# A change to a kernel

A Trainium2 kernel in Tile for eight cores. Each change is traced through the code before it is run; then its result is given, and at the end why.

## The inputs

From the reference program:

~~~python
D_MODEL = 1024
BATCH = 1
SEQ = 512
DEPTH = 2
D_MIX = D_MODEL
D_A = D_MIX // 2
N_HEADS_A = 8
HEAD_DIM_A = D_A // N_HEADS_A
CHUNK = 128
D_B = D_MIX - D_A
N_GROUPS_B = 8
HYENA_ORDER = 2
N_PROJ_B = HYENA_ORDER + 1
SHORT_K = 3
IN_COLS = 2 * D_A + N_PROJ_B * D_B
FILTER_EMB = 33
FILTER_BANDS = (FILTER_EMB - 1) // 2
FILTER_WIDTH = 64
FILTER_OUT_SCALE = 0.1
DECAY_TARGET = 1e-2
FAST_DECAY_PCT = 0.3
SLOW_DECAY_PCT = 1.5
MAX_DECAY = math.log(DECAY_TARGET) / FAST_DECAY_PCT
MIN_DECAY = math.log(DECAY_TARGET) / SLOW_DECAY_PCT
D_FF = 2816
HALF_STEP = 0.5
RMS_EPS = 1e-6
LN_EPS = 1e-5
kernel_name = 'hybrid_gmlp_hyena_macaron_encoder'
_drawn_inputs = setup_float32
def setup_float32(seed: int = 0) -> dict:
    key = jax.random.key(0)
    ks = iter(jax.random.split(key, 40))
    def nrm(shape, scale):
        return jax.random.normal(next(ks), shape, jnp.float32) * scale
    def gain(shape):
        return 1.0 + nrm(shape, 0.05)
    L = DEPTH
    return {
        'x': nrm((BATCH, SEQ, D_MODEL), 1.0),
        'ffn1_pre_g': gain((L, D_MODEL)),
        'ffn1_w_gate': nrm((L, D_MODEL, D_FF), D_MODEL ** -0.5),
        'ffn1_w_up': nrm((L, D_MODEL, D_FF), D_MODEL ** -0.5),
        'ffn1_w_down': nrm((L, D_FF, D_MODEL), D_FF ** -0.5),
        'ffn1_post_g': gain((L, D_MODEL)),
        'mix_pre_g': gain((L, D_MODEL)),
        'mix_w_in': nrm((L, D_MODEL, IN_COLS), D_MODEL ** -0.5),
        'gmlp_ln_g': gain((L, D_A)),
        'gmlp_ln_b': nrm((L, D_A), 0.02),
        'gmlp_w_s': nrm((L, N_HEADS_A, CHUNK, CHUNK), CHUNK ** -0.5),
        'gmlp_b_s': gain((L, N_HEADS_A, CHUNK)),
        'hy_conv_w': nrm((L, SHORT_K, N_PROJ_B * D_B), SHORT_K ** -0.5),
        'hy_conv_b': nrm((L, N_PROJ_B * D_B), 0.02),
        'hy_filt_w1': nrm((L, FILTER_EMB, FILTER_WIDTH), FILTER_EMB ** -0.5),
        'hy_filt_b1': nrm((L, FILTER_WIDTH), 0.1),
        'hy_filt_w2': nrm((L, FILTER_WIDTH, FILTER_WIDTH), FILTER_WIDTH ** -0.5),
        'hy_filt_b2': nrm((L, FILTER_WIDTH), 0.1),
        'hy_filt_w3': nrm((L, FILTER_WIDTH, FILTER_WIDTH), FILTER_WIDTH ** -0.5),
        'hy_filt_b3': nrm((L, FILTER_WIDTH), 0.1),
        'hy_filt_freq': gain((L, FILTER_WIDTH)),
        'hy_filt_w_out': nrm((L, FILTER_WIDTH, HYENA_ORDER * 2 * D_B), FILTER_OUT_SCALE * FILTER_WIDTH ** -0.5),
        'hy_skip': nrm((L, HYENA_ORDER, D_B), 0.5),
        'mix_w_out': nrm((L, D_MIX, D_MODEL), D_MIX ** -0.5),
        'mix_post_g': gain((L, D_MODEL)),
        'ffn2_pre_g': gain((L, D_MODEL)),
        'ffn2_w_gate': nrm((L, D_MODEL, D_FF), D_MODEL ** -0.5),
        'ffn2_w_up': nrm((L, D_MODEL, D_FF), D_MODEL ** -0.5),
        'ffn2_w_down': nrm((L, D_FF, D_MODEL), D_FF ** -0.5),
        'ffn2_post_g': gain((L, D_MODEL)),
    }
def setup_float32(seed=0):
    import zlib
    import numpy as np
    out = dict(_drawn_inputs(seed))
    spreads = {}
    factors = {'gmlp_ln_b': 4.33}
    for name, (base, spread) in spreads.items():
        noise = np.random.default_rng([zlib.crc32(name.encode()), seed]).standard_normal(out[name].shape)
        drawn = base * np.exp(spread * noise) if base else spread * noise
        out[name] = __import__('jax').numpy.asarray(drawn.astype(out[name].dtype))
    for name, factor in factors.items():
        out[name] = (out[name] * factor).astype(out[name].dtype)
    return out
def setup_inputs():
    return {k: jnp.asarray(v).astype(jnp.bfloat16) for k, v in setup_float32(0).items()}
~~~

## The kernel

This version passes the check below. Parts that the changes do not touch are left out, as marked.

~~~python
import math
import ml_dtypes
import numpy as np
import concourse.bass as bass
from concourse import mybir
BF = mybir.dt.bfloat16
F32 = mybir.dt.float32
ALU = mybir.AluOpType
ACTF = mybir.ActivationFunctionType
AX = mybir.AxisListType
GROUPS = [list(range(8))]
ALL8 = ("core_a", "core_b", "hbm")
L = 2
KM = [128, 128, 96]
TWO_PI = 2.0 * math.pi
MAGIC = 1.5 * 2.0**23
def input_shard_spec():
    col = (None, None, ALL8)
    return {
        "ffn1_w_gate": col, "ffn1_w_up": col, "ffn1_w_down": (None, ALL8, None),
        "ffn2_w_gate": col, "ffn2_w_up": col, "ffn2_w_down": (None, ALL8, None),
        "gmlp_ln_g": (None, ALL8), "gmlp_ln_b": (None, ALL8),
        "gmlp_w_s": (None, ALL8, None, None), "gmlp_b_s": (None, ALL8, None),
        "hy_skip": (None, None, ALL8),
    }
# ... lines 26 to 50 left out
def kq(j):
    return (j % 4) * 2 + j // 4
def weave(gen, points, hooks=None, finish=True):
    hooks = {} if hooks is None else hooks
    for i, p in enumerate(points):
        f = (lambda: next(gen, None)) if i + 1 < len(points) or not finish else (lambda: run(gen))
        hooks.setdefault(p, []).append(f)
    return hooks
def run(gen):
    for _ in gen:
        pass
class K:
    def __init__(self, tc, ins, outs):
        self.tc, self.nc, self.ins, self.out = tc, tc.nc, ins, outs[0]
        self.gates = {}
    def dep(self, later, earlier):
        self.tc.add_manual_dep(
            later.ins, earlier.ins.name,
            mybir.DependencyInfo(mybir.DependencyClass.Sync, mybir.DependencyReason.DATA),
            reason="pace",
        )
    def mm_tile(self, shape, dt=F32):
        return self.ps.tile(shape, dt, tag="mm", bufs=4, name="mmps")
    def warm(self, n, tag="wm"):
        ps = self.ps.tile([128, 512], F32, tag=tag, bufs=4 if tag == "mm" else 1, name="wm")
        for _ in range(n):
            self.nc.tensor.matmul(ps[:], lhsT=self.zeros[:, 0:128], rhs=self.zeros[:], start=True, stop=True)
    def load(self, dst, src, after=None):
        d = self.nc.sync.dma_start(out=dst, in_=src)
        if after is not None:
            self.dep(d, after)
        return d
    def table(self, func):
        t = self.sm.tile([128, 1], F32, tag="tab", bufs=1, name="tab")
        self.nc.scalar.activation(out=t[:], in_=self.mhalf, func=func, scale=-1.0)
    def ffn_weights(self, pre, l):
        p = self.wp
        wg = p.tile([128, 8, 352], BF, name=f"{pre}g{l}")
        wu = p.tile([128, 8, 352], BF, name=f"{pre}u{l}")
        wd = p.tile([128, 3, 1024], BF, name=f"{pre}d{l}")
        return wg, wu, wd
    def load_gu(self, pre, l, w, after=None, half=None, pieces=None):
        pieces = range(4) if half is None and pieces is None else pieces if half is None else (2 * half, 2 * half + 1)
        for i in pieces:
            k = i // 2 * 4
            dst, nm = ((w[0], "_w_gate"), (w[1], "_w_up"))[i % 2]
            src = self.ins[pre + nm][l].rearrange("(k p) n -> p k n", p=128)
            self.load(dst[:, k:k + 4, :], src[:, k:k + 4], after)
    def load_dn(self, pre, l, w, after=None):
        src = self.ins[pre + "_w_down"][l]
        self.load(w[2][:, 0:2, :], src[0:256, :].rearrange("(k p) n -> p k n", p=128), after)
        self.load(w[2][0:96, 2, :], src[256:352, :], after)
    def load_win(self, l, after=None):
        src = self.ins["mix_w_in"][l].rearrange("(k p) (b c) -> b p k c", p=128, c=512)
        for i, b in enumerate((2, 3, 0, 4, 1)):
            self.load(self.win[l][:, :, i], src[b][:, :, bass.ds(self.pid * 64, 64)], after)
    def load_wout(self, l, after=None):
        src = self.ins["mix_w_out"][l]
        self.load(self.wout[l][0:64, :], src[bass.ds(self.pid * 64, 64), :], after)
        self.load(self.wout[l][64:128, :], src[bass.ds(self.pid * 64 + 512, 64), :], after)
    def rsqrt(self, v, tag):
        r = self.sm.tile([128, 1], F32, tag=tag, bufs=2, name=tag)
        self.nc.gpsimd.tensor_tensor(out=r[:], in0=v, in1=self.mhalf, op=ALU.pow)
        return r
    def scaled(self, x, r2):
        h = self.sm.tile([128, 256], BF, tag="h", bufs=2, name="h")
        self.nc.vector.tensor_scalar(out=h[:], in0=x[:], scalar1=r2[:], scalar2=None, op0=ALU.mult)
        return h
    def send_h(self, half, h, pre_idx):
        nc, tc = self.nc, self.tc
        tp = [self.ps.tile([128, 128], BF, tag="bt", bufs=2, name="tp") for _ in range(2)]
        for u in range(2):
            nc.tensor.transpose(tp[u][:], h[:, u * 128:(u + 1) * 128], self.ident)
        hT = [self.sm.tile([128, 32, 4], BF, tag=f"hT{u}", bufs=2, name="hT") for u in range(2)]
        ev = self.ev[half]
        with tc.collective(replica_groups=GROUPS, shared_outs=[e[:] for e in ev], sems=2, stream=f"ag{half}") as cc:
            for u in range(2):
                g = self.cv[:, pre_idx * 8:(pre_idx + 1) * 8].rearrange("d (q u) -> d u q", u=2)[:, u, :]
                ev_done = nc.vector.tensor_tensor(
                    out=hT[u][:].rearrange("d x q -> d q x"), in0=tp[u][:].rearrange("d (q x) -> d q x", q=4),
                    in1=g.unsqueeze(2).broadcast_to([128, 4, 32]), op=ALU.mult,
                )
# ... lines 133 to 137 left out
    def norm_local(self, half):
        nc = self.nc
        xt, h0 = self.xt[half], self.h0[half]
        p = self.sm.tile([128, 2, 2], F32, tag="np", bufs=2, name="np")
        dg, tail = [], []
        def inv(t):
            v = self.sm.tile([128, 1], F32, tag=f"nv{t}", bufs=1, name="nv")
            nc.scalar.activation(out=v[:], in_=p[:, t, 0:1], func=ACTF.Sqrt, bias=p[:, t, 1:2])
            return v
        for t in range(2):
            for c in range(2):
                xs = xt[:, t, c * 512:(c + 1) * 512]
                acc = p[:, t, c:c + 1]
                if c == 1:
                    junk = self.sm.tile([128, 512], F32, tag="fa", bufs=1, name="fa")
                    nc.vector.scalar_tensor_tensor(out=junk[:], in0=xs, scalar=1.0 / 1024, in1=xs, op0=ALU.mult,
                                                   op1=ALU.mult, accum_out=acc)
                else:
                    junk = self.sm.tile([128, 512], BF, tag="junkN", bufs=2, name="junkN")
# ... lines 157 to 162 left out
        for t in range(2 * half):
            v = self.sm.tile([128, 1], F32, tag="nv", bufs=2, name="nv")
# ... lines 165 to 168 left out
        for t in range(2):
            d = self.sm.tile([128, 128], BF, tag="nd", bufs=2, name="nd")
# ... lines 171 to 198 left out
    def own_norm(self):
        nc = self.nc
        st = self.sm.tile([128, 2], F32, tag="st0", bufs=1, name="st0")
        for half in range(2):
            nc.vector.tensor_copy(self.x[half][:], self.xb[half][:])
        yield
        for half in range(2):
            junk = self.sm.tile([128, 256], BF, tag="junkA2", bufs=2, name="junkA2")
            nc.scalar.activation(out=junk[:], in_=self.xb[half][:], func=ACTF.Square, accum_out=st[:, half:half + 1])
        yield
        pm = self.ps.tile([128, 4], F32, tag="bt", bufs=2, name="pm")
        nc.tensor.matmul(pm[:, 0:2], lhsT=self.blk, rhs=st[:], start=True, stop=True)
        for half in range(2):
            nc.vector.tensor_scalar(out=self.msx[half][:], in0=pm[:, half:half + 1], scalar1=1e-6, scalar2=None, op0=ALU.add)
    def exchange(self, half, part):
        tc = self.tc
        rv = self.rv[half]
        with tc.collective(replica_groups=GROUPS, shared_outs=[r[:] for r in rv], sems=2, stream=f"rs{half}") as cc:
            for c in range(2):
                n = cc.remote_dma_broadcast_einops(
                    rv[c][:], part[c][:].rearrange("p q t n -> p (q t) n"), remote_sem=cc.sems[c],
                    rearrange="R (S p) f n -> S (f p) R n")
            for c in range(2):
                cc.wait_inc(cc.sems[c], n, acquire=[rv[c][:]])
    def sum_pe(self, rv, tag):
        s = self.mm_tile([128, 128]) if tag == "mm" else self.ps.tile([128, 128], F32, tag="bs", bufs=1, name="s")
        for r in range(8):
            self.summed = self.nc.tensor.matmul(s[:], lhsT=self.ident, rhs=rv[:, r, :], start=(r == 0), stop=(r == 7))
        return s
    def boundary(self, half, kind, l, pre_idx, fast=False, defer=False, late=True, root=False, table=None):
# ... lines 229 to 232 left out
        sx = self.sm.tile([128, 2, 2], F32, tag="sx", bufs=2, name="sx")
        sg = self.sm.tile([128, 256], F32, tag="sg", bufs=2, name="sg")
        junk = lambda t, dt: self.sm.tile([128, 128], dt, tag=t, bufs=2, name=t)
        cs = [slice(0, 128), slice(128, 256)]
        def square(c, s):
            nc.scalar.activation(out=junk("junkA", BF)[:], in_=s[:], func=ACTF.Square, accum_out=st[:, c:c + 1])
        def gained(c, s):
            nc.vector.scalar_tensor_tensor(out=sg[:, cs[c]], in0=s[:], scalar=scale, in1=self.post[kind][:, l, cs[c]],
                                           op0=ALU.mult, op1=ALU.mult)
        def cross(c):
            if pre_idx is not None:
                nc.scalar.activation(out=junk("junkA", BF)[:], in_=sg[:, cs[c]], func=ACTF.Square,
                                     accum_out=sx[:, 1, c:c + 1])
                nc.vector.scalar_tensor_tensor(out=junk("junkV", F32)[:], in0=sg[:, cs[c]], scalar=2.0, in1=x[:, cs[c]],
                                               op0=ALU.mult, op1=ALU.mult, accum_out=sx[:, 0, c:c + 1])
# ... lines 248 to 257 left out
        else:
            s0 = self.sm.tile([128, 128], F32, tag="trs", bufs=2, name="trs")
# ... lines 260 to 269 left out
        pm = self.ps.tile([128, 4], F32, tag="bt", bufs=2, name="pm")
        if root:
            for i, c in enumerate((2, 0, 1)):
                nc.tensor.matmul(pm[:, 0:1], lhsT=self.blk, rhs=st[:, c:c + 1], start=(i == 0), stop=(i == 2))
            r = self.sm.tile([128, 1], F32, tag="r1", bufs=2, name="r1")
# ... lines 275 to 278 left out
        else:
            nc.tensor.matmul(pm[:, 0:3], lhsT=self.blk, rhs=st[:], start=True, stop=True)
            v1 = self.sm.tile([128, 1], F32, tag="v1", bufs=2, name="v1")
            nc.vector.tensor_reduce(out=v1[:], in_=pm[:, 0:3], axis=AX.X, op=ALU.add)
            r = self.rsqrt(v1[:], "r1")
        if pre_idx is None:
            if not root:
                yield
            xo = self.sm.tile([128, 256], BF, tag="h", bufs=2, name="xo")
# ... lines 288 to 292 left out
        pm2 = self.ps.tile([128, 4], F32, tag="bt", bufs=2, name="pm2")
        nc.tensor.matmul(pm2[:], lhsT=self.blk, rhs=sx[:].rearrange("p k c -> p (k c)"), start=True, stop=True)
        cx = self.sm.tile([128, 2], F32, tag="cx", bufs=2, name="cx")
# ... lines 296 to 300 left out
        t1 = self.sm.tile([128, 1], F32, tag="t1", bufs=2, name="t1")
        nc.vector.tensor_scalar(out=t1[:], in0=cx[:, 1:2], scalar1=r[:], scalar2=cx[:, 0:1], op0=ALU.mult, op1=ALU.add)
        v2 = self.sm.tile([128, 1], F32, tag="v2", bufs=2, name="v2")
# ... lines 304 to 312 left out
    def send_unscaled(self, half, pre_idx, sg, r, cx):
        nc, tc = self.nc, self.tc
        x = self.x[half]
        h = self.sm.tile([128, 256], BF, tag="h", bufs=2, name="h")
# ... lines 317 to 321 left out
        t1 = self.sm.tile([128, 1], F32, tag="t1", bufs=2, name="t1")
        nc.vector.tensor_scalar(out=t1[:], in0=cx[:, 1:2], scalar1=r[:], scalar2=cx[:, 0:1], op0=ALU.mult, op1=ALU.add)
        v2 = self.sm.tile([128, 1], F32, tag="v2", bufs=2, name="v2")
# ... lines 325 to 327 left out
        d2 = self.sm.tile([32, 32], F32, tag="d2", bufs=2, name="d2")
# ... lines 329 to 333 left out
        mine = self.sm.tile([128, 32], F32, tag="rmine", bufs=2, name="rmine")
        nc.scalar.copy(out=mine[:], in_=pr[:])
        R = self.R
# ... lines 337 to 339 left out
    def send_out(self, half, xo):
        tc, nc = self.tc, self.nc
        ev = self.xt[half][:].rearrange("p t (r n) -> p (t r) n", r=4)
        pieces = [slice(i, i + 32) for i in range(0, 128, 32)]
        with tc.collective(replica_groups=GROUPS, shared_outs=[ev[c] for c in pieces], sems=4, stream=f"ag{half}") as cc:
            for i, c in enumerate(pieces):
                n = cc.remote_dma_broadcast_einops(ev[c], xo[c], remote_sem=cc.sems[i], repeat="R p f -> S p R f")
            for i, c in enumerate(pieces):
                cc.wait_inc(cc.sems[i], n, acquire=[ev[c]])
    def store_out(self, half, after=None):
        nc, ev = self.nc, self.xt[half][:].rearrange("p t (r n) -> p (t r) n", r=4)
        dst = self.out[0, half * 256:(half + 1) * 256, :].rearrange("(r s) (q n) -> q s r n", r=8, q=4)
        for q in range(4):
            eng = nc.sync if q % 2 == 0 or half == 0 else nc.scalar
            d = eng.dma_start(out=dst[q], in_=ev[q * 32:q * 32 + 32])
            if after is not None:
                self.dep(d, after)
    def tok(self, half, j):
        return self.ev[half][j // 4][:].rearrange("p r (x q) -> p (r x) q", q=4)[:, :, j % 4]
    def hview(self, half, j, first):
        src = self.h0[half][:, j, :] if first else self.tok(half, j)
        return src.rearrange("p (r t x) -> p t r x", r=8, t=2)
    def ffn_half(self, w, half, kind, l, hooks, R=None):
# ... lines 363 to 368 left out
        aT = self.sm.tile([128, 3, 256], BF, tag=f"aT{half}", bufs=1, name="aT")
        point = 0
        def at():
            nonlocal point
            self.last = mm
            for f in hooks.get(point, ()):
                f()
            point += 1
        for m in range(3):
            M = KM[m]
            for i, wt in enumerate((wg, wu)):
# ... lines 380 to 387 left out
                if i == 0:
                    sil = self.sm.tile([128, 256], BF, tag="sil", bufs=3, name="sil")
                    pre = ps
                    if R is not None:
                        pre = self.sm.tile([128, 256], F32, tag="gpre", bufs=2, name="gpre")
# ... lines 393 to 402 left out
        def down(ps, k, i, qs):
            K = KM[k]
            nc.tensor.matmul(ps, lhsT=aT[:K, k, (i % 2) * 128:(i % 2) * 128 + 128], rhs=self.cols(wd[:K, k, :], i // 2)[:, qs],
                             start=(k == 0), stop=(k == 2))
# ... lines 407 to 428 left out
    def part_tiles(self, half):
        return [self.sm.tile([128, 4, 2, 128], BF, tag=f"part{half}{c}", bufs=1, name="part") for c in range(2)]
    def cols(self, w, c):
        return w.rearrange("k (q c n) -> k c q n", q=4, c=2)[:, c]
    def put_part(self, part, ps, i, act=(0,)):
        o = part[i // 2][:, :, i % 2, :]
        src = ps[:].rearrange("p (a n) -> p a n", a=4)
        if i in act:
            self.nc.scalar.copy(out=o, in_=src)
        else:
            self.nc.vector.tensor_copy(o, src)
    def in_a(self, l, half):
        nc, w = self.nc, self.win[l]
        ps = self.mm_tile([128, 256])
        for j in range(8):
            nc.tensor.matmul(ps[:], lhsT=w[:, kq(j), 0:2, :],
                             rhs=self.tok(half, j), start=(j == 0), stop=(j == 7))
        nc.vector.tensor_copy(self.p01[:, 1 + half * 256:1 + (half + 1) * 256], ps[:])
    def in_v(self, l, half):
        nc, w = self.nc, self.win[l]
        ps = self.mm_tile([128, 2, 64])
        for t in range(2):
            for j in range(8):
                nc.tensor.matmul(ps[:, t, :], lhsT=self.tok(half, j)[:, t * 128:(t + 1) * 128],
                                 rhs=w[:, kq(j), 4, :], start=(j == 0), stop=(j == 7))
        return ps
    def gelu_v(self, half, ps):
        self.nc.scalar.activation(out=self.vg[half][:], in_=ps[:], func=ACTF.Gelu)
    def stats_v(self, half):
        nc, tc = self.nc, self.tc
        vg = self.vg[half]
        vst = self.sm.tile([128, 4], F32, tag=f"vst{half}", bufs=1, name="vst")
        nc.vector.tensor_reduce(out=vst[:, 0:2], in_=vg[:], axis=AX.X, op=ALU.add)
        sq = self.sm.tile([128, 2, 64], F32, tag="vsq", bufs=2, name="vsq")
        nc.vector.tensor_tensor(out=sq[:], in0=vg[:], in1=vg[:], op=ALU.mult)
        nc.vector.tensor_reduce(out=vst[:, 2:4], in_=sq[:], axis=AX.X, op=ALU.add)
        va = self.vall[half]
        with tc.collective(replica_groups=GROUPS, shared_outs=[va[:]], sems=1, stream=f"st{half}") as cc:
            n = cc.remote_dma_broadcast_einops(va[:], vst[:], remote_sem=cc.sems[0], repeat="R p f -> S p R f")
            cc.wait_inc(cc.sems[0], n, acquire=[va[:]])
    def in_b(self, l, half):
        nc, w = self.nc, self.win[l]
        ps = self.mm_tile([128, 256])
        for j in range(8):
            mm = nc.tensor.matmul(ps[:], lhsT=w[:, kq(j), 2:4, :],
                                  rhs=self.tok(half, j), start=(j == 0), stop=(j == 7))
        nc.scalar.copy(out=self.p2[64:128, 1 + half * 256:1 + (half + 1) * 256], in_=ps[64:128, :])
        nc.scalar.activation(out=self.ug[:, half * 256:(half + 1) * 256], in_=ps[0:64, :], func=ACTF.Gelu)
        self.gates[("in", l, half)] = mm
    def conv01(self, l, lo, hi):
        nc = self.nc
        ps = self.mm_tile([128, hi - lo, 128])
        for n in range(lo, hi):
            for k in range(3):
                nc.tensor.matmul(ps[:, n - lo, :], lhsT=self.p01[:, n * 128 + k:n * 128 + k + 128],
                                 rhs=self.dg[:, l * 3 + k, :], start=(k == 0), stop=(k == 2))
        for c in (slice(0, 64), slice(64, 128)):
            nc.vector.tensor_tensor(out=self.zc[:, lo:hi, c], in0=ps[:, :, c],
                                    in1=self.cb[:, l:l + 1, c].broadcast_to([128, hi - lo, 64]), op=ALU.add)
    def conv2(self, l, half):
        nc = self.nc
        hs = slice(64, 128)
        lo, hi = (0, 255) if half == 0 else (255, 512)
        ps = self.mm_tile([128, 512])
        for k in range(3):
            nc.tensor.matmul(ps[:, 0:hi - lo], lhsT=self.dg[hs, 6 + l * 3 + k, :], rhs=self.p2[hs, lo + k:hi + k],
                             start=(k == 0), stop=(k == 2))
        nc.scalar.activation(out=self.p2c[hs, lo:hi], in_=ps[hs, 0:hi - lo], func=ACTF.Identity,
                             bias=self.cv[hs, 60 + l:61 + l])
    def gmlp_norm(self, half):
        nc = self.nc
        tl = lambda n, w: self.sm.tile([128, w], F32, tag=n, bufs=2, name=n)
# ... lines 501 to 513 left out
        vn = self.sm.tile([128, 2, 64], BF, tag="vn", bufs=2, name="vn")
# ... lines 515 to 518 left out
    def gmlp_mix(self, l, half, vn):
        nc = self.nc
        ps = self.mm_tile([128, 2, 128])
        for t in range(2):
            nc.tensor.matmul(ps[0:64, t, :], lhsT=vn[:, t, :], rhs=self.wsT[:, l, :], start=True, stop=True)
        return ps
    def gmlp_gate(self, l, half, ps):
        nc = self.nc
        tg = self.sm.tile([64, 2, 128], F32, tag="tg", bufs=2, name="tg")
        nc.vector.scalar_tensor_tensor(
            out=tg[:], in0=ps[0:64], scalar=self.cv[0:64, 60 + l:61 + l],
            in1=self.E[:, l, :].unsqueeze(1).broadcast_to([64, 2, 128]), op0=ALU.mult, op1=ALU.add)
        nc.vector.tensor_tensor(out=self.ym_view(half, slice(0, 64)),
                                in0=tg[:].rearrange("p n (r t x) -> p (n r) t x", t=2, x=16),
                                in1=self.ug[:, half * 256:(half + 1) * 256].rearrange("p (r t x) -> p r t x", t=2, x=16),
                                op=ALU.mult)
    def ym_view(self, half, rows):
        return self.ym[rows, half].rearrange("c t (r x) -> c r t x", r=8)
    def spectrum_mul(self, l, o, z, fill=None):
        nc = self.nc
        Us = []
        for g in range(2):
            U = self.mm_tile([128, 2, 2, 64])
# ... lines 542 to 549 left out
        for g in range(2):
            Ub = self.sm.tile([128, 2, 2, 64], BF, tag="hU", bufs=2, name="hU")
# ... lines 552 to 556 left out
        for g in range(2):
            Ub = Ubs[g]
            A = self.sm.tile([128, 2, 2, 64], BF, tag="hA", bufs=2, name="hA")
            B = self.sm.tile([128, 2, 2, 64], BF, tag="hB", bufs=2, name="hB")
            Y = self.sm.tile([128, 2, 2, 64], BF, tag=f"hY{g}", bufs=2, name="hY")
# ... lines 562 to 568 left out
    def hyena1(self, l, fill, late):
# ... lines 570 to 576 left out
        z1 = self.sm.tile([128, 4, 64], BF, tag="z1", bufs=1, name="z1")
# ... lines 578 to 603 left out
    def gate2(self, half, y2):
        c = slice(half * 256, half * 256 + 256)
        self.nc.vector.tensor_tensor(out=self.ym_view(half, slice(64, 128)),
                                     in0=y2[half][64:128, :].rearrange("p (r t x) -> p r t x", t=2, x=16),
                                     in1=self.p2c[64:128, c].rearrange("p (r t x) -> p r t x", t=2, x=16), op=ALU.mult)
    def out_proj(self, l, half):
        nc = self.nc
        part = self.part_tiles(half)
        for i in range(4):
            ps = self.mm_tile([128, 512])
            nc.tensor.matmul(ps[:], lhsT=self.ym[:, half, i % 2, :], rhs=self.cols(self.wout[l][:], i // 2),
                             start=True, stop=True)
            self.put_part(part, ps, i, (0, 2))
        self.exchange(half, part)
    def filters(self):
# ... lines 619 to 621 left out
        for i in range(3):
            ps = self.ps.tile([128, 512], F32, tag="wm", bufs=1, name="fps")
            nc.tensor.matmul(ps[:], lhsT=lhs, rhs=h[:], start=True, stop=True)
            a = self.sm.tile([128, 512], F32, tag="fa", bufs=1, name="fa")
            nc.scalar.activation(out=a[:], in_=ps[:], func=ACTF.Identity, scale=self.fq[:], bias=self.fb[:, i:i + 1])
            yield
            k = self.sm.tile([128, 512], F32, tag="fk", bufs=1, name="fk")
# ... lines 629 to 631 left out
            h = self.sm.tile([128, 512], BF, tag="fh", bufs=2, name="fh")
# ... lines 633 to 637 left out
    def prep_taps(self):
        nc = self.nc
        self.fwp = self.cp.tile([128, 2, 2, 2, 64], BF, name="fwp")
        w = self.fwo[:].rearrange("r (o d) c -> r d o c", d=2)
        for k, j, sign in ((0, 0, 1.0), (0, 1, 1.0), (1, 0, 1.0), (1, 1, -1.0)):
            d = nc.gpsimd.tensor_scalar(out=self.fwp[:, k, j], in0=w[:, k], scalar1=sign, scalar2=None, op0=ALU.mult)
            self.dep(d, self.last)
    def taps(self, l, split=False):
# ... lines 646 to 648 left out
        sd = self.sm.tile([128, 4, 2, 2, 64], BF, tag="fs", bufs=2, name="fs")
        flat = lambda t: t.rearrange("r j o c -> r (j o c)")
        pss = []
        for n2 in range(2):
            ps = self.ps.tile([128, 2, 2, 2, 64], F32, tag="wm", bufs=1, name="tapps") if n2 == 0 or not split else \
# ... lines 654 to 670 left out
    def taps_out(self, l, sd, n2, ps):
# ... lines 672 to 679 left out
        if n2 == 0:
            lag0 = self.sm.tile([1, 2, 64], F32, tag="lag0", bufs=1, name="lag0")
# ... lines 682 to 700 left out
    def setup_first(self, C, w):
        nc, ins = self.nc, self.ins
        cp = self.cp
        self.xt = [cp.tile([128, 2, 1024], BF, name=f"xt{h}") for h in range(2)]
        self.h0 = [cp.tile([128, 8, 256], BF, name=f"h0{h}") for h in range(2)]
        def load_x(half, t):
            r = half * 256 + t * 128
            self.load(self.xt[half][:, t, :], ins["x"][0, r:r + 128, :])
        self.mhalf4 = cp.tile([128, 4], F32, name="mhalf4")
        nc.gpsimd.memset(self.mhalf4[:], -0.5)
        self.mhalf = self.mhalf4[:, 0:1]
        c1 = cp.tile([128, 384], BF, name="c1")
        V1 = cp.tile([16, 128], BF, name="V1")
        load_x(0, 0)
        nc.scalar.dma_start(out=self.xt[0][:, 1, :], in_=ins["x"][0, 128:256, :])
        self.load(c1[:], C["c1"][:, :])
        nc.scalar.dma_start(out=V1[:], in_=ins["ffn1_pre_g"].rearrange("l (k p) -> (l k) p", p=128))
        self.ident = c1[:, 0:128]
        self.blk = c1[:, 128:384].bitcast(F32)
        self.table(ACTF.Sqrt)
        self.load_gu("ffn1", 0, w, pieces=(0, 2))
        self.zeros = cp.tile([128, 512], BF, name="zeros")
        nc.gpsimd.memset(self.zeros[:], 0.0)
        self.zT = cp.tile([33, 512], BF, name="zT")
        nc.gpsimd.dma_start(out=self.zT[:], in_=C["zT"][:, :])
        fw1 = cp.tile([33, 2, 64], BF, name="fw1")
        nc.gpsimd.dma_start(out=fw1[:], in_=ins["hy_filt_w1"].rearrange("l e w -> e l w"))
        self.fw1 = fw1[:].rearrange("e l w -> e (l w)")
        self.zero = self.zeros[0:1, 0:256]
        self.pid = nc.sync.partition_id()
        self.xb = [cp.tile([128, 256], BF, name=f"xb{h}") for h in range(2)]
        self.x = [cp.tile([128, 256], F32, name=f"x{h}") for h in range(2)]
        self.msx = [cp.tile([128, 1], F32, name=f"msx{h}") for h in range(2)]
        self.VR = cp.tile([64, 128], BF, name="VR")
        nc.gpsimd.memset(self.VR[:], 0.0)
        for i, nm in enumerate(("hy_filt_b1", "hy_filt_b2", "hy_filt_b3", "hy_filt_freq")):
            nc.gpsimd.dma_start(out=self.VR[46 + i:47 + i, :], in_=ins[nm].rearrange("l w -> (l w)").unsqueeze(0))
        self.warm(5)
        first = self.norm_local(0)
        next(first)
        next(first)
        self.cv = cp.tile([128, 128], F32, name="cv")
        psv = self.ps.tile([128, 128], BF, tag="bt", bufs=2, name="psv")
        nc.tensor.transpose(psv[:, 0:16], V1[:], self.ident[0:16, 0:16])
        nc.vector.tensor_copy(self.cv[:, 0:16], psv[:, 0:16])
        self.warm(2)
        self.st = []
        for half in range(2):
            self.st.append(cp.tile([128, 3], F32, name=f"st{half}"))
            nc.gpsimd.memset(self.st[half][:, 2:3], 256e-6)
        run(first)
        self.table(ACTF.Silu)
        for t in range(2):
            d = nc.gpsimd.dma_start(out=self.xt[1][:, t, :], in_=ins["x"][0, 256 + t * 128:384 + t * 128, :])
            self.dep(d, self.normed)
    def load_own(self):
        for half in range(2):
            src = self.ins["x"][0, half * 256:(half + 1) * 256, :].rearrange("(r s) (q n) -> r q s n", r=8, q=4)
            self.load(self.xb[half][:], src[bass.ds(self.pid, 1)].rearrange("r q s n -> (r q) s n"))
    def loads_mid(self, C, after, dn):
        nc, ins = self.nc, self.ins
        cp = self.cp
        def ld(dst, src):
            self.load(dst, src, after)
        P64 = bass.ds(self.pid * 64, 64)
        cw = ins["hy_conv_w"].rearrange("l k (b c) -> (l k) b c", c=512)
        cbv = ins["hy_conv_b"].rearrange("l (b c) -> l b c", c=512)
        VR = self.VR
        self.post = {}
        def post(kind, nm):
            t = cp.tile([128, 2, 256], BF, name="post_" + nm)
            for l in range(2):
                ld(t[:, l, :], ins[nm][l].rearrange("(q n) -> q n", q=4).unsqueeze(1).broadcast_to([4, 32, 256]))
            self.post[kind] = t
        self.load_gu("ffn1", 0, self.w0, pieces=(1, 3))
        ld(VR[0:16, :], ins["mix_pre_g"].rearrange("l (k p) -> (l k) p", p=128))
        ld(VR[16:32, :], ins["ffn2_pre_g"].rearrange("l (k p) -> (l k) p", p=128))
        ld(VR[32:38, :].rearrange("r (b c) -> r b c", b=2), cw[:, 0:2, P64])
        ld(VR[38:44, 64:128], cw[:, 2, P64])
        ld(VR[44:46, 64:128], cbv[:, 2, P64])
        ld(VR[44:46, 0:64], ins["gmlp_ln_g"][:, :])
        self.fwr = cp.tile([128, 2, 64], BF, name="fwr")
        for i, nm in enumerate(("hy_filt_w2", "hy_filt_w3")):
            ld(self.fwr[:, i, :], ins[nm].rearrange("l w v -> (l w) v"))
        dn()
        self.load_own()
        post(0, "ffn1_post_g")
        self.fwo = cp.tile([128, 4, 64], BF, name="fwo")
        ld(self.fwo[:], ins["hy_filt_w_out"].rearrange("l w (a c) -> (l w) a c", c=512)[:, :, P64])
        self.dec = cp.tile([128, 4, 64], F32, name="dec")
        ld(self.dec[:], C["dec"][:, P64].rearrange("(n p) c -> p n c", p=128))
        self.skip = cp.tile([1, 2, 2, 64], BF, name="skip")
        ld(self.skip[:], ins["hy_skip"][:, :, :].unsqueeze(0))
        for kind, nm in ((1, "mix_post_g"), (2, "ffn2_post_g")):
            post(kind, nm)
        self.cb = cp.tile([128, 2, 128], BF, name="cb")
        for l in range(2):
            ld(self.cb[:, l, :].rearrange("p (b c) -> p b c", b=2), cbv[l, 0:2, P64].partition_broadcast(128))
        self.lnb = cp.tile([128, 2, 64], BF, name="lnb")
        ld(self.lnb[:], ins["gmlp_ln_b"][:, :].partition_broadcast(128))
        self.ws = cp.tile([128, 2, 128], BF, name="ws")
        ld(self.ws[:], ins["gmlp_w_s"][:, 0].rearrange("l m c -> m l c"))
        self.bs = cp.tile([1, 2, 128], BF, name="bs")
        ld(self.bs[:], ins["gmlp_b_s"].rearrange("l h m -> h l m"))
    def prep_cols(self):
        nc, cp = self.nc, self.cp
        psv = self.ps.tile([128, 128], BF, tag="bt", bufs=2, name="psv")
        nc.tensor.transpose(psv[:, 0:64], self.VR[:], self.ident[0:64, 0:64])
        nc.vector.tensor_copy(self.cv[:, 16:80], psv[:, 0:64])
        self.fq = cp.tile([128, 1], F32, name="fq")
        nc.vector.tensor_scalar(out=self.fq[:], in0=self.cv[:, 65:66], scalar1=1.0 / TWO_PI, scalar2=None, op0=ALU.mult)
        self.fb = cp.tile([128, 3], F32, name="fb")
        nc.vector.tensor_scalar(out=self.fb[:], in0=self.cv[:, 62:65], scalar1=self.fq[:], scalar2=None, op0=ALU.mult)
        self.fwb = cp.tile([128, 2, 128], BF, name="fwb")
        nc.gpsimd.memset(self.fwb[:], 0.0)
    def prep_fwb(self):
        nc = self.nc
        for l in range(2):
            c = slice(l * 64, l * 64 + 64)
            nc.vector.tensor_copy(self.fwb[c, :, c], self.fwr[c])
    def prep_diag(self, l, part):
        for k in range(3):
            i = part * 6 + l * 3 + k
            eng = self.nc.vector if l == 0 else self.nc.gpsimd
            d = eng.tensor_scalar(out=self.dg[:, i, :], in0=self.ident, scalar1=self.cv[:, 48 + i:49 + i],
                                  scalar2=None, op0=ALU.mult)
            if l:
                self.dep(d, self.last)
    def prep_mix(self):
        nc, cp = self.nc, self.cp
        self.wsT = cp.tile([128, 2, 128], BF, name="wsT")
        pst = self.ps.tile([128, 2, 128], BF, tag="wm", bufs=1, name="pst")
        for l in range(2):
            nc.tensor.transpose(pst[:, l, :], self.ws[:, l, :], self.ident)
        nc.vector.tensor_copy(self.wsT[:], pst[:])
        ones = cp.tile([1, 64], BF, name="ones")
        nc.gpsimd.memset(ones[:], 1.0)
        yield
        self.E = cp.tile([64, 2, 128], F32, name="E")
        pse = self.ps.tile([64, 2, 128], F32, tag="wm", bufs=1, name="pse")
        for l in range(2):
            nc.tensor.matmul(pse[:, l, :], lhsT=self.lnb[:, l, :], rhs=self.wsT[:, l, :], start=True, stop=False)
            nc.tensor.matmul(pse[:, l, :], lhsT=ones[:], rhs=self.bs[:, l, :], start=False, stop=True)
        nc.vector.tensor_copy(self.E[:], pse[:])
    def load_rows(self, dst, src, after, halves=(0, 1)):
        n = dst.shape[1]
        for k in (h * (n // 2) for h in halves):
            self.load(dst[:, k:k + n // 2], src[k * 128:(k + n // 2) * 128, :].rearrange("(k p) f -> p k f", p=128), after)
    def build(self):
        nc, tc, ins = self.nc, self.tc, self.ins
        C = _constants(nc)
        E = mybir.EngineType
        with tc.sbuf_pool(name="wp", bufs=1) as self.wp, tc.sbuf_pool(name="cp", bufs=1) as self.cp, \
                tc.sbuf_pool(name="sm", bufs=1) as self.sm, tc.psum_pool(name="ps", bufs=1) as self.ps, \
                tc.manual_schedule(engines={E.PE, E.Activation, E.DVE}):
            cp = self.cp
            W = {}
            for l in range(2):
                for pre in ("ffn1", "ffn2"):
                    W[pre, l] = W[pre, 0] if pre == "ffn1" and l else self.ffn_weights(pre, l)
            self.win = [self.wp.tile([128, 8, 5, 64], BF, name=f"win{l}") for l in range(2)]
            self.wout = [self.wp.tile([128, 1024], BF, name=f"wout{l}") for l in range(2)]
            self.F = self.wp.tile([128, 4, 1024], BF, name="F")
            self.FT = self.wp.tile([128, 8, 512], BF, name="FT")
            self.Kr = [self.wp.tile([128, 2, 4, 64], BF, name=f"Kr{l}") for l in range(2)]
            self.Ki = [self.wp.tile([128, 2, 4, 64], BF, name=f"Ki{l}") for l in range(2)]
            self.ev = [[cp.tile([128, 8, 128], BF, name=f"ev{h}{u}") for u in range(2)] for h in range(2)]
            self.rv = [[cp.tile([128, 8, 128], BF, name=f"rv{h}{c}") for c in range(2)] for h in range(2)]
            self.p01 = cp.tile([128, 514], BF, name="p01")
            self.p2 = cp.tile([128, 514], BF, name="p2")
            self.p2c = cp.tile([128, 512], BF, name="p2c")
            self.ug = cp.tile([64, 512], BF, name="ug")
            self.vg = [cp.tile([128, 2, 64], F32, name=f"vg{h}") for h in range(2)]
            self.R = cp.tile([128, 8, 32], F32, name="R")
            self.ones32 = cp.tile([32, 128], F32, name="ones32")
            nc.gpsimd.memset(self.ones32[:], 1.0)
            self.vall = [cp.tile([128, 8, 4], F32, name=f"vall{h}") for h in range(2)]
            self.zc = cp.tile([128, 4, 128], BF, name="zc")
            self.ym = cp.tile([128, 2, 2, 128], BF, name="ym")
            self.dg = cp.tile([128, 12, 128], BF, name="dg")
            self.w0 = W["ffn1", 0]
            self.setup_first(C, W["ffn1", 0])
            self.loads_mid(C, None, lambda: self.load_dn("ffn1", 0, W["ffn1", 0]))
            for t in (self.p01, self.p2):
                nc.gpsimd.memset(t[:, 0:1], 0.0)
                nc.gpsimd.memset(t[:, 513:514], 0.0)
            BP = (2, 4, 7, 8, 12, 13)
            for l in range(2):
                w = W["ffn1", l]
                mid = (lambda: self.load_win(l, self.last), lambda: self.load_wout(l, self.last))
                add = lambda hooks, p, *f: hooks.setdefault(p, []).extend(f)
                diag = [lambda q=q, l=l: self.prep_diag(l, q) for q in range(2)]
                if l == 0:
                    tp = self.taps(l)
                if l == 0:
                    hooks = {7: [self.prep_cols], 9: [self.prep_fwb]}
                    flt = self.filters()
                    weave(self.norm_local(1), (5, 7, 10, 11, 13), hooks)
                    step = lambda: next(flt, None)
                    for p in (8, 9, 12, 13, 14, 16):
                        add(hooks, p, step)
                else:
                    hooks = weave(self.boundary(1, 2, 0, 1), BP, {2: [mid[0]], 9: [mid[1]]})
                    add(hooks, 3, lambda: self.prep_diag(1, 1))
                part = self.ffn_half(w, 0, 0, l, hooks)
                self.exchange(0, part)
                hooks = weave(self.boundary(0, 0, l, 2 + l), BP)
                if l == 0:
                    add(hooks, 3, mid[0])
                    add(hooks, 6, lambda: self.load_rows(self.F, C["F"], self.last))
                    add(hooks, 0, self.prep_taps)
                    hooks[2].insert(0, step)
                    for p in (3, 5):
                        add(hooks, p, step)
                    weave(self.own_norm(), (0, 1, 3), hooks)
                    weave(self.prep_mix(), (5, 13), hooks)
                    weave(tp, (8, 9, 10, 11, 12), hooks)
                else:
                    pass
                add(hooks, 9, lambda: self.table(ACTF.Sqrt))
                part = self.ffn_half(w, 1, 0, l, hooks)
                self.exchange(1, part)
                if l == 0:
                    for q in range(2):
                        diag[q]()
                bn = self.boundary(1, 0, l, 2 + l, fast=True, late=False, root=True, table=ACTF.Gelu)
                sp = self.spectrum(l)
                self.in_a(l, 0)
                next(bn)
                next(sp)
                next(bn)
                if l == 0:
                    self.load_rows(self.FT, C["FT"], self.summed, (0,))
                next(bn)
                ps = self.in_v(l, 0)
                next(bn)
                self.gelu_v(0, ps)
                self.in_b(l, 0)
                run(bn)
                self.stats_v(0)
                w = W["ffn2", l]
                if l == 0:
                    self.load_rows(self.FT, C["FT"], self.hT_done, (1,))
                else:
                    self.load_gu("ffn2", l, w, after=self.hT_done, pieces=(0,))
                self.conv01(l, 0, 1)
                run(sp)
                self.in_a(l, 1)
                ps = self.in_v(l, 1)
                self.gelu_v(1, ps)
                vn = [self.gmlp_norm(0)]
                self.conv01(l, 1, 4)
                self.stats_v(1)
                def fill1():
                    self.in_b(l, 1)
                    self.conv2(l, 0)
                    g = self.gates["in", l, 1]
                    if l == 0:
                        self.load_wout(l, g)
                    self.load_gu("ffn2", l, w, after=g, pieces=(1, 2, 3) if l else None)
                    self.load_dn("ffn2", l, w, after=g)
                self.hyena1(l, fill1, (lambda: vn.append(self.gmlp_norm(1)),
                                       lambda: self.gmlp_gate(l, 0, self.gmlp_mix(l, 0, vn[0]))))
                mx = []
                def fill2():
                    self.conv2(l, 1)
                    mx.append(self.gmlp_mix(l, 1, vn[1]))
                    self.warm(4)
                self.hyena2(l, fill2, lambda: self.gmlp_gate(l, 1, mx[0]))
                self.table(ACTF.Sqrt)
                self.out_proj(l, 0)
                self.out_proj(l, 1)
                bn = self.boundary(0, 1, l, 4 + l, fast=True, defer=True, root=True, table=ACTF.Silu)
                bb = self.boundary(1, 1, l, 4 + l, fast=True)
                fill = (lambda n: next(tp)) if l == 0 else self.warm
                if l == 0:
                    tp = self.taps(1, split=True)
                self.warm(1)
                next(bn)
                next(bn)
                fill(2)
                next(bn)
                fill(2)
                if l:
                    self.warm(2, "mm")
                next(bn)
                next(bn)
                next(bb)
                next(bb)
                self.warm(3, "wm" if l else "mm")
                hooks = {0: [lambda: next(bb), lambda: run(bn)]}
                if l == 0:
                    add(hooks, 0, lambda: next(tp))
                weave(bb, (0, 5, 10), hooks)
                if l == 0:
                    add(hooks, 1, lambda: self.load_gu("ffn1", 1, W["ffn1", 1], self.last, half=0))
                    add(hooks, 2, lambda: run(tp))
                part = self.ffn_half(w, 0, 2, l, hooks, self.R)
                self.exchange(0, part)
                hooks = weave(self.boundary(0, 2, l, 1 if l == 0 else None), BP if l == 0 else (3, 5, 7, 8))
                if l == 0:
                    add(hooks, 2, lambda: self.load_gu("ffn1", 1, W["ffn1", 1], self.last, half=1))
                    add(hooks, 3, lambda: self.prep_diag(1, 0))
                    add(hooks, 4, lambda: self.load_dn("ffn1", 1, W["ffn1", 1], self.last))
                part = self.ffn_half(w, 1, 2, l, hooks)
                self.exchange(1, part)
            bn = self.boundary(1, 2, 1, None, fast=True, root=True)
            self.table(ACTF.Sqrt)
            next(bn)
            self.store_out(0, self.summed)
            next(bn)
            run(bn)
            self.store_out(1)
def kernel(tc, ins, outs):
    K(tc, ins, outs).build()
~~~

## The check

Each version is built for the chip and then run in the instruction-level simulator with its race detector on. The run must end, and the outputs must be finite and agree with the reference within bounds. A version can fail by a data race, a semaphore race, a deadlock, NaN or inf, wrong values, a read of memory that it has not written, or a refusal by the build. The simulator fills memory that was never written with NaN and refuses most reads of bytes that still belong to an earlier tile. Tile gives a tile its slot at its first write; tiles of one tag take their slots in the order in which the code first writes them, while other ready work may be reordered; a deadlock over slots is found when the kernel is built.

## Change 1, to the kernel above

~~~diff
--- before.py
+++ after.py
@@ -913,8 +913,8 @@
                     for p in (3, 5):
                         add(hooks, p, step)
                     weave(self.own_norm(), (0, 1, 3), hooks)
-                    weave(self.prep_mix(), (5, 13), hooks)
-                    weave(tp, (8, 9, 10, 11, 12), hooks)
+                    weave(self.prep_mix(), (5, 7), hooks)
+                    weave(tp, (8, 9, 10, 12, 14), hooks)
                 else:
                     pass
                 add(hooks, 9, lambda: self.table(ACTF.Sqrt))
~~~

### Trace

1. The diff has one hunk, in `build`, inside the `l == 0` branch that prepares hooks for `ffn_half(w, 1, 0, l, hooks)`. `weave(self.prep_mix(), (5, 13), hooks)` becomes `(5, 7)`, which touches PSUM tag `wm` (bufs=1; tiles `pst`, `pse`) and SBUF `wsT`, `ones`, `E`. `weave(tp, (8, 9, 10, 11, 12), hooks)` becomes `(8, 9, 10, 12, 14)`, which touches tag `wm` (`tapps`), `fs`, `lag0` and the products of `taps`. No shape, index or semaphore changes.

2. Trips of `prep_mix`. `weave` gives point 5 `next(gen, None)` and point 7 `run(gen)`. Trip one stops at the single `yield`, after the `pst` transposes, the copy into `wsT` and the memset of `ones`. Trip two does `E` and `pse`. The body is complete at point 7 instead of 13, and both halves still run, in the same order.

3. Are the operands of the second half written by point 7? `nc.tensor.matmul(pse[:, l, :], lhsT=self.lnb[:, l, :], rhs=self.wsT[:, l, :], start=True, stop=False)` reads `lnb`, loaded in `loads_mid` by `ld(self.lnb[:], ...)`, and `wsT`, copied at point 5. The second matmul reads `ones`, memset before the yield, and `bs`, the last load of `loads_mid`. That call is issued before any `ffn_half`, with `after` None. The `sync` loads paced by `self.last` (`mid[0]` at 3, `F` at 6) come after it, so none can hold `bs` behind a later matmul. Tile makes the waits from the tile accesses. This closes.

4. Does `pse` accumulate properly in its new place? For l=0 the pair runs start=True, then start=False, stop=True; then l=1 does the same in the other 512 bytes per partition. The Trainium skill's PSUM page says a first matmul clears bits over the whole bank and not data, so the l=1 start leaves the finished l=0 sums in place. `nc.vector.tensor_copy(self.E[:], pse[:])` reads both. Values do not change.

5. Order over the single `wm` slot. At point 5 the list holds `step` first (added by `for p in (3, 5)`), then `prep_mix`. Earlier trips of `filters` use `fps`; then `pst` at 5, `pse` at 7, `tapps` from 8. Could `pse` wait on a tile whose reader is issued later? The reader of `pst` is the `wsT` copy, already on the vector queue at 5. The reader of `pse` is the `E` copy, issued in the same hook at 7. So `tapps` at 8 waits on an instruction already queued. Formerly `pse` followed `tapps`; now it precedes it, and nothing printed takes `wm` between 8 and 14. No slot cycle arises.

6. Trips of `tp`: points 8, 9, 10 and 12 each take one `next`, and 14 takes `run(gen)`, so the generator has the same five calls. Is point 14 reached? `at()` and its calls are partly left out, but the preceding half-0 call of the same `ffn_half` places `step` at 14 and 16, which indicates that the count goes that far; the number for half 1 is not printed.

7. What newly lies between the calls? The boundary holds BP = (2, 4, 7, 8, 12, 13). At 12 the boundary hook is first in the list, and then the fourth trip of `taps`. The boundary's last trip at 13 now falls between the fourth and fifth trips; it may allocate `bt` tiles. Could `taps` hold a `bt`, `bs` or `mm` tile across that gap? The printed allocation names `wm` for `tapps` when `split` is false, and the rest of `taps` and `taps_out` is left out. The visible SBUF tags `fs` and `lag0` are not used by the boundary. No printed line shows a held slot in common.

8. Consumers. `E` is first read in `gmlp_gate`, well after the half-1 FFN, so an earlier write is harmless. The taps' products feed the later mixer; `sp = self.spectrum(l)` and `hyena1` come after `ffn_half` has returned and `self.exchange(1, part)` has been issued. Finishing at 14 still precedes them in the code. `F` is requested at 6 and any read of it waits on its load. The filter output that `taps` reads is complete at the same point as before, since the first trip remains at 8 and the steps at 2, 3, 5 are unmoved.

9. Neighbours on the scalar engine: `self.table(ACTF.Sqrt)` at 9 remains after the other entries of hook 9. A later `taps` trip moves no table correctness, because the function's table is loaded where an activation needs it.

10. Weighing: the riskiest new access is `pse` taking the `wm` slot at point 7, closed by the `wsT` copy issued at 5. The residue is the unprinted `taps` body around point 13 and the existence of point 14. The forecast is a pass.

Verdict before the run: it passes the check (chance of passing: 87 in 100).

### Result

The version passed the check.

## Why change 1 passed

A near version deadlocked:

~~~text
concourse.bass_interp.DeadlockException: Deadlock detected!
Tile pse_666 (needed by I-667, InstMatmult from kernel.py::842) is waiting for a slot of tag 'wm' of pool 'ps' (bufs=1); all of that tag's slots are held by tapps_641.
If the tiles on a line above must be live at the same time, raise bufs= for their tag or give some of them another tag.
Core 0, ins I-668, InstMatmult from kernel.py::843 deadlocked waiting for instruction I-667, InstMatmult from kernel.py::842 to start in instruction I-668
Core 0, ins I-669, InstMatmult from kernel.py::842 deadlocked waiting for instruction I-668, InstMatmult from kernel.py::843 to start in instruction I-669
[cut]
~~~

From that version to this one:

~~~diff
--- before.py
+++ after.py
@@ -914,5 +914,5 @@
                         add(hooks, p, step)
                     weave(self.own_norm(), (0, 1, 3), hooks)
-                    weave(self.prep_mix(), (5, 13), hooks)
+                    weave(self.prep_mix(), (5, 7), hooks)
                     weave(tp, (8, 9, 10, 12, 14), hooks)
                 else:
~~~

The easy break is the single `wm` slot (`bufs=1`). `tapps` is allocated with `tag="wm", bufs=1`, and so is `pse`. The changed `taps` schedule leaves one hook free between its fourth trip, at 12, and its last, at 14.

In the near version `weave(self.prep_mix(), (5, 13), hooks)` put `pse` in exactly that gap. The message says that `pse_666` needs a slot of `wm` and that the slot is held by `tapps_641`. So a `tapps` tile outlives a yield of `taps`. Its last use is likely in the trip at 14, queued behind the work of 13; those lines are left out. The build found the cycle, so no program reached a chip.

Here `weave(self.prep_mix(), (5, 7), hooks)` runs the `pse` matmuls and `nc.vector.tensor_copy(self.E[:], pse[:])` at 7, before the first `taps` trip at 8. `pst` is read into `wsT` at 5, so `pse` finds its slot released by work already issued, and no printed `wm` claimant remains in the gap. The original kernel was protected differently: `taps` ended at 12, before `pse` at 13.

The rule comes from the message and the stated slot behaviour: a claimant cannot be issued ahead of the holder's last use when that use must follow it.

The trace in hindsight. Step 5 decided it: `pse` now precedes `tapps`, and its own readers are queued first.

Step 7 asked only whether `taps` held "a `bt`, `bs` or `mm` tile across that gap". The near run shows that the tile held at 13 is in `wm`, so the two edited lines depend on each other, which the trace never said. Step 10's named access is sound, but the hook avoided at 13 was the sharper risk.

Step 6 inferred point 14 from half 0, and step 7 rested on the left-out bodies of `taps` and `boundary`. The pass settles that the boundary's trip at 13 causes no slot cycle and supports point 14 being reached.

To carry over. When interleaved generators share a one-slot tag and their hook points move, check every gap between a generator's trips for another claimant of that tag, because a tile may stay held across a yield.
